# Score matmuls of the attention units: zero-padded two-head product split into two 64-row products, with a new layout of scores in PSUM banks 2 and 3

A Trainium2 kernel in raw Bass, reviewed for correctness before it was run.

## The reference

~~~python
import math
import jax, jax.numpy as jnp
from jax import lax
import numpy as np
D_MODEL = 1024
BATCH = 1
SEQ = 256
DEPTH = 1
PLE_DIM = 256
HEAD_DIM = 64
NSA_HEADS = 8
NSA_KV_GROUPS = 2
NSA_GROUP_SIZE = NSA_HEADS // NSA_KV_GROUPS
NSA_CMP_LEN = 32
NSA_CMP_STRIDE = 16
NSA_SLC_BLOCK = 64
NSA_SLC_TOPK = 16
NSA_LOCAL_BLOCKS = 2
NSA_WINDOW = 512
DSA_HEADS = 8
IDX_HEADS = 8
IDX_DIM = 32
DSA_TOPK_MAX = 256
Q_BLOCK = 128
REL_BUCKETS = 32
REL_MAX_EXACT = 16
REL_MAX_DIST = 128
N_EXPERTS = 32
TOP_K = 4
D_FF = 1024
SWIGLU_LIMIT = 7.0
SWIGLU_ALPHA = 1.702
MOE_ROWS = 256
EPS = 1e-6
NEG_INF = -1e30
NSA_W = NSA_HEADS * HEAD_DIM
DSA_W = DSA_HEADS * HEAD_DIM
IN_SPLITS = (NSA_W, 6 * NSA_KV_GROUPS * HEAD_DIM, 3 * NSA_HEADS, DSA_W, DSA_W, DSA_W,
             IDX_HEADS * IDX_DIM, IDX_DIM, IDX_HEADS, D_MODEL, D_MODEL)
D_IN = sum(IN_SPLITS)
kernel_name = "hybrid_nsa_dsa_moe_block"
def rmsnorm(x, g):
    xf = x.astype(jnp.float32)
    y = xf * lax.rsqrt(jnp.mean(xf * xf, axis=-1, keepdims=True) + EPS)
    return (y * g.astype(jnp.float32)).astype(x.dtype)
def rel_bucket(dist):
    n = jnp.maximum(dist, 0)
    nf = jnp.maximum(n, 1).astype(jnp.float32)
    large = REL_MAX_EXACT + (jnp.log(nf / REL_MAX_EXACT) / math.log(REL_MAX_DIST / REL_MAX_EXACT)
                             * (REL_BUCKETS - REL_MAX_EXACT)).astype(jnp.int32)
    large = jnp.minimum(large, REL_BUCKETS - 1)
    return jnp.where(n < REL_MAX_EXACT, n, large)
def masked_softmax(logits, mask):
    logits = jnp.where(mask, logits.astype(jnp.float32), NEG_INF)
    m = jnp.max(logits, axis=-1, keepdims=True)
    e = jnp.where(mask, jnp.exp(logits - m), 0.0)
    return e / jnp.maximum(jnp.sum(e, axis=-1, keepdims=True), 1e-30)
def split_cols(z, sizes):
    out, o = [], 0
    for s in sizes:
        out.append(z[..., o:o + s])
        o += s
    return out
def nsa_mixer(q, kv, gate_logits, pe_ck, w_ck1, w_ck2, pe_cv, w_cv1, w_cv2, g_q, g_k, rel_tab):
    B, S, _ = q.shape
    G, R, dh = NSA_KV_GROUPS, NSA_GROUP_SIZE, HEAD_DIM
    q = rmsnorm(q.reshape(B, S, G, R, dh), g_q) * (dh ** -0.5)
    kv = kv.reshape(B, S, 6, G, dh)
    k_cmp_raw, v_cmp_raw, k_slc, v_slc, k_win, v_win = [kv[:, :, j] for j in range(6)]
    n_cmp = (S - NSA_CMP_LEN) // NSA_CMP_STRIDE + 1
    cmp_start = jnp.arange(n_cmp) * NSA_CMP_STRIDE
    cmp_tok = cmp_start[:, None] + jnp.arange(NSA_CMP_LEN)[None, :]
    cmp_end = cmp_start + NSA_CMP_LEN - 1
    def compress(z, pe, w1, w2):
        zb = z[:, cmp_tok] + pe[None, None, :, None, :]
        hdn = jax.nn.silu(jnp.einsum('bclgd,lde->bcge', zb, w1))
        return jnp.einsum('bcge,ed->bcgd', hdn, w2)
    k_cmp = rmsnorm(compress(k_cmp_raw, pe_ck, w_ck1, w_ck2), g_k)
    v_cmp = compress(v_cmp_raw, pe_cv, w_cv1, w_cv2)
    n_slc = S // NSA_SLC_BLOCK
    slc_start = jnp.arange(n_slc) * NSA_SLC_BLOCK
    overlap = jnp.maximum(
        jnp.minimum(cmp_start[:, None] + NSA_CMP_LEN, slc_start[None, :] + NSA_SLC_BLOCK)
        - jnp.maximum(cmp_start[:, None], slc_start[None, :]), 0).astype(jnp.float32) / NSA_CMP_LEN
    n_sel = min(NSA_SLC_TOPK, n_slc)
    n_ar = jnp.arange(n_slc)
    k_slc = rmsnorm(k_slc, g_k).transpose(0, 2, 1, 3)
    v_slc = v_slc.transpose(0, 2, 1, 3)
    pad = ((0, 0), (0, 0), (NSA_WINDOW, 0), (0, 0))
    k_win = jnp.pad(rmsnorm(k_win, g_k).transpose(0, 2, 1, 3), pad)
    v_win = jnp.pad(v_win.transpose(0, 2, 1, 3), pad)
    gates = jax.nn.sigmoid(gate_logits.astype(jnp.float32)).astype(q.dtype).reshape(B, S, G, R, 3)
    tab = rel_tab.reshape(REL_BUCKETS, G, R).transpose(1, 2, 0)
    b_ix = jnp.arange(B)[:, None, None, None]
    g_ix = jnp.arange(G)[None, :, None, None]
    g5 = jnp.arange(G)[None, :, None, None, None]
    r5 = jnp.arange(R)[None, None, :, None, None]
    def block(blk):
        t0 = blk * Q_BLOCK
        t = t0 + jnp.arange(Q_BLOCK)
        qb = lax.dynamic_slice_in_dim(q, t0, Q_BLOCK, axis=1)
        gb = lax.dynamic_slice_in_dim(gates, t0, Q_BLOCK, axis=1)
        mask_c = cmp_end[None, :] <= t[:, None]
        lc = (jnp.einsum('btgrd,bcgd->bgrtc', qb, k_cmp).astype(jnp.float32)
              + tab[:, :, rel_bucket(t[:, None] - cmp_end[None, :])])
        pc = masked_softmax(lc, mask_c)
        o_c = jnp.einsum('bgrtc,bcgd->btgrd', pc.astype(v_cmp.dtype), v_cmp)
        imp = jnp.einsum('bgrtc,cn->bgtn', pc, overlap)
        cur = t // NSA_SLC_BLOCK
        valid = slc_start[None, :] <= t[:, None]
        forced = valid & ((n_ar[None, :] == 0) | (n_ar[None, :] > cur[:, None] - NSA_LOCAL_BLOCKS))
        score = jnp.where(forced, jnp.inf, jnp.where(valid, imp, -jnp.inf))
        _, sel = lax.top_k(score, n_sel)
        tok = (sel[..., None] * NSA_SLC_BLOCK + jnp.arange(NSA_SLC_BLOCK)).reshape(
            B, G, Q_BLOCK, n_sel * NSA_SLC_BLOCK)
        ks = k_slc[b_ix, g_ix, tok]
        vs = v_slc[b_ix, g_ix, tok]
        ls = (jnp.einsum('btgrd,bgtkd->bgrtk', qb, ks).astype(jnp.float32)
              + tab[g5, r5, rel_bucket(t[:, None] - tok)[:, :, None]])
        ps = masked_softmax(ls, (tok <= t[:, None])[:, :, None])
        o_s = jnp.einsum('bgrtk,bgtkd->btgrd', ps.astype(vs.dtype), vs)
        kw = lax.dynamic_slice_in_dim(k_win, t0, Q_BLOCK + NSA_WINDOW, axis=2)
        vw = lax.dynamic_slice_in_dim(v_win, t0, Q_BLOCK + NSA_WINDOW, axis=2)
        s = t0 - NSA_WINDOW + jnp.arange(Q_BLOCK + NSA_WINDOW)
        d = t[:, None] - s[None, :]
        mask_w = (d >= 0) & (d < NSA_WINDOW) & (s[None, :] >= 0)
        lw = jnp.einsum('btgrd,bgsd->bgrts', qb, kw).astype(jnp.float32) + tab[:, :, rel_bucket(d)]
        pw = masked_softmax(lw, mask_w)
        o_w = jnp.einsum('bgrts,bgsd->btgrd', pw.astype(vw.dtype), vw)
        o = gb[..., 0:1] * o_c + gb[..., 1:2] * o_s + gb[..., 2:3] * o_w
        return o.reshape(B, Q_BLOCK, NSA_W)
    out = lax.map(block, jnp.arange(S // Q_BLOCK))
    return out.transpose(1, 0, 2, 3).reshape(B, S, NSA_W)
def dsa_mixer(q, k, v, iq, ik, iw, g_q, g_k, rel_tab):
    B, S, _ = q.shape
    H, dh = DSA_HEADS, HEAD_DIM
    q = rmsnorm(q.reshape(B, S, H, dh), g_q) * (dh ** -0.5)
    k = rmsnorm(k.reshape(B, S, H, dh), g_k)
    v = v.reshape(B, S, H, dh)
    iq = iq.reshape(B, S, IDX_HEADS, IDX_DIM) * (IDX_DIM ** -0.5)
    iw = iw * (IDX_HEADS ** -0.5)
    n_keep = min(DSA_TOPK_MAX, S // 4)
    s_ar = jnp.arange(S)
    b_ix = jnp.arange(B)[:, None, None]
    def block(blk):
        t0 = blk * Q_BLOCK
        t = t0 + jnp.arange(Q_BLOCK)
        qi = lax.dynamic_slice_in_dim(iq, t0, Q_BLOCK, axis=1)
        wi = lax.dynamic_slice_in_dim(iw, t0, Q_BLOCK, axis=1)
        idx_score = jnp.einsum('bth,bths->bts', wi.astype(jnp.float32),
                               jax.nn.relu(jnp.einsum('bthd,bsd->bths', qi, ik).astype(jnp.float32)))
        idx_score = jnp.where(s_ar[None, :] <= t[:, None], idx_score, -jnp.inf)
        _, sel = lax.top_k(idx_score, n_keep)
        kg = k[b_ix, sel]
        vg = v[b_ix, sel]
        qb = lax.dynamic_slice_in_dim(q, t0, Q_BLOCK, axis=1)
        dist = t[:, None] - sel
        logits = (jnp.einsum('bthd,btkhd->bhtk', qb, kg).astype(jnp.float32)
                  + jnp.moveaxis(rel_tab[rel_bucket(dist)], -1, 1))
        pr = masked_softmax(logits, (dist >= 0)[:, None])
        o = jnp.einsum('bhtk,btkhd->bthd', pr.astype(vg.dtype), vg)
        return o.reshape(B, Q_BLOCK, DSA_W)
    out = lax.map(block, jnp.arange(S // Q_BLOCK))
    return out.transpose(1, 0, 2, 3).reshape(B, S, DSA_W)
def moe_ffn(h, w_r, b_r, w1, b1, w2, b2):
    B, S, D = h.shape
    N = B * S
    hf = h.reshape(N, D)
    logits = (hf @ w_r + b_r).astype(jnp.float32)
    top_val, top_idx = lax.top_k(logits, TOP_K)
    top_w = jax.nn.softmax(top_val, axis=-1)
    e_flat = top_idx.reshape(-1)
    tok_flat = jnp.repeat(jnp.arange(N, dtype=jnp.int32), TOP_K)
    w_flat = top_w.reshape(-1)
    order = jnp.argsort(e_flat)
    e_sorted, tok_sorted, w_sorted = e_flat[order], tok_flat[order], w_flat[order]
    counts = jnp.bincount(e_flat, length=N_EXPERTS)
    padded = (counts + MOE_ROWS - 1) // MOE_ROWS * MOE_ROWS
    pad_end = jnp.cumsum(padded)
    pad_start = pad_end - padded
    start = jnp.cumsum(counts) - counts
    dest = pad_start[e_sorted] + jnp.arange(N * TOP_K) - start[e_sorted]
    n_chunks = -(-(N * TOP_K) // MOE_ROWS) + N_EXPERTS
    P = n_chunks * MOE_ROWS
    row_tok = jnp.full((P,), N, jnp.int32).at[dest].set(tok_sorted)
    row_w = jnp.zeros((P,), jnp.float32).at[dest].set(w_sorted)
    chunk_e = jnp.minimum(jnp.searchsorted(pad_end, jnp.arange(n_chunks) * MOE_ROWS, side='right'),
                          N_EXPERTS - 1)
    h_pad = jnp.concatenate([hf, jnp.zeros((1, D), hf.dtype)], axis=0)
    def expert_rows(args):
        tok, e = args
        xe = h_pad[tok]
        gu = xe @ w1[e] + b1[e]
        gate = jnp.minimum(gu[:, :D_FF], SWIGLU_LIMIT)
        lin = jnp.clip(gu[:, D_FF:], -SWIGLU_LIMIT, SWIGLU_LIMIT)
        act = (lin + 1) * gate * jax.nn.sigmoid(SWIGLU_ALPHA * gate)
        return act @ w2[e] + b2[e]
    rows = lax.map(expert_rows, (row_tok.reshape(n_chunks, MOE_ROWS), chunk_e))
    rows = rows.reshape(P, D) * row_w[:, None].astype(rows.dtype)
    y = jax.ops.segment_sum(rows, row_tok, num_segments=N + 1)[:N]
    return y.reshape(B, S, D)
def setup_inputs(seed: int = 0) -> dict:
    key = jax.random.key(seed)
    ks = jax.random.split(key, 32)
    f32 = jnp.float32
    def nrm(k, shape, fan_in):
        return jax.random.normal(k, shape, f32) * (fan_in ** -0.5)
    def gain(k, shape):
        return 1.0 + 0.1 * jax.random.normal(k, shape, f32)
    L, dh = DEPTH, HEAD_DIM
    return {
        "x": jax.random.normal(ks[0], (BATCH, SEQ, D_MODEL), f32),
        "p": jax.random.normal(ks[1], (DEPTH, BATCH, SEQ, PLE_DIM), f32),
        "w_in": nrm(ks[2], (L, D_MODEL, D_IN), D_MODEL),
        "g_mix": gain(ks[3], (L, D_MODEL)),
        "g_q_nsa": gain(ks[4], (L, dh)),
        "g_k_nsa": gain(ks[5], (L, dh)),
        "g_q_dsa": gain(ks[6], (L, dh)),
        "g_k_dsa": gain(ks[7], (L, dh)),
        "pe_ck": 0.5 * jax.random.normal(ks[8], (L, NSA_CMP_LEN, dh), f32),
        "w_ck1": nrm(ks[9], (L, NSA_CMP_LEN, dh, dh), NSA_CMP_LEN * dh),
        "w_ck2": nrm(ks[10], (L, dh, dh), dh),
        "pe_cv": 0.5 * jax.random.normal(ks[11], (L, NSA_CMP_LEN, dh), f32),
        "w_cv1": nrm(ks[12], (L, NSA_CMP_LEN, dh, dh), NSA_CMP_LEN * dh),
        "w_cv2": nrm(ks[13], (L, dh, dh), dh),
        "w_branch_a": nrm(ks[14], (L, NSA_W, D_MODEL), NSA_W),
        "w_branch_b": nrm(ks[15], (L, DSA_W, D_MODEL), DSA_W),
        "w_out": nrm(ks[16], (L, D_MODEL, D_MODEL), D_MODEL),
        "rel_bias": 0.5 * jax.random.normal(ks[17], (REL_BUCKETS, NSA_HEADS + DSA_HEADS), f32),
        "g_ffn": gain(ks[18], (L, D_MODEL)),
        "w_router": nrm(ks[19], (L, D_MODEL, N_EXPERTS), D_MODEL),
        "b_router": 0.01 * jax.random.normal(ks[20], (L, N_EXPERTS), f32),
        "w_e1": nrm(ks[21], (L, N_EXPERTS, D_MODEL, 2 * D_FF), D_MODEL),
        "b_e1": 0.01 * jax.random.normal(ks[22], (L, N_EXPERTS, 2 * D_FF), f32),
        "w_e2": nrm(ks[23], (L, N_EXPERTS, D_FF, D_MODEL), D_FF),
        "b_e2": 0.01 * jax.random.normal(ks[24], (L, N_EXPERTS, D_MODEL), f32),
        "g_ple": gain(ks[25], (L, D_MODEL)),
        "w_ple": nrm(ks[26], (L, PLE_DIM, D_MODEL), PLE_DIM),
        "w_ple_gate": nrm(ks[27], (L, D_MODEL, D_MODEL), D_MODEL),
    }
def reference(x, p, w_in, g_mix, g_q_nsa, g_k_nsa, g_q_dsa, g_k_dsa, pe_ck, w_ck1, w_ck2,
              pe_cv, w_cv1, w_cv2, w_branch_a, w_branch_b, w_out, rel_bias, g_ffn, w_router,
              b_router, w_e1, b_e1, w_e2, b_e2, g_ple, w_ple, w_ple_gate):
    rel_nsa = rel_bias[:, :NSA_HEADS]
    rel_dsa = rel_bias[:, NSA_HEADS:]
    for i in range(DEPTH):
        h = rmsnorm(x, g_mix[i])
        z = h @ w_in[i]
        nq, nkv, ngate, dq, dk, dv, iq, ik, iw, ga, gb = split_cols(z, IN_SPLITS)
        o_a = nsa_mixer(nq, nkv, ngate, pe_ck[i], w_ck1[i], w_ck2[i], pe_cv[i], w_cv1[i], w_cv2[i],
                        g_q_nsa[i], g_k_nsa[i], rel_nsa)
        o_b = dsa_mixer(dq, dk, dv, iq, ik, iw, g_q_dsa[i], g_k_dsa[i], rel_dsa)
        merged = (jax.nn.sigmoid(ga) * (o_a @ w_branch_a[i])
                  + jax.nn.sigmoid(gb) * (o_b @ w_branch_b[i]))
        x = x + merged @ w_out[i]
        x = x + moe_ffn(rmsnorm(x, g_ffn[i]), w_router[i], b_router[i],
                        w_e1[i], b_e1[i], w_e2[i], b_e2[i])
        x = x + jax.nn.sigmoid(rmsnorm(x, g_ple[i]) @ w_ple_gate[i]) * (p[i] @ w_ple[i])
    return x
_drawn_inputs = setup_inputs
def setup_inputs(seed=0):
    import zlib
    import numpy as np
    out = dict(_drawn_inputs(seed))
    spreads = {}
    factors = {'b_router': 2.967, 'b_e1': 8.0, 'b_e2': 8.0, 'g_ple': 3.34}
    for name, (base, spread) in spreads.items():
        noise = np.random.default_rng([zlib.crc32(name.encode()), seed]).standard_normal(out[name].shape)
        drawn = base * np.exp(spread * noise) if base else spread * noise
        out[name] = __import__('jax').numpy.asarray(drawn.astype(out[name].dtype))
    for name, factor in factors.items():
        out[name] = (out[name] * factor).astype(out[name].dtype)
    return out
~~~

## The kernel before

This version passed the check below.

Parts that the change does not touch are left out, as marked.

~~~python
import math
from contextlib import ExitStack
import numpy as np
import concourse.bass as bass
from concourse import mybir
F32 = mybir.dt.float32
BF16 = mybir.dt.bfloat16
I32 = mybir.dt.int32
ALU = mybir.AluOpType
ACT = mybir.ActivationFunctionType
AX = mybir.AxisListType
P = 128
SEQ, DM = 256, 1024
TT = SEQ // P
KT = DM // P
DH, HEADS, GROUPS, HPG = 64, 8, 2, 4
CMP_LEN, CMP_STRIDE = 32, 16
NCMP = (SEQ - CMP_LEN) // CMP_STRIDE + 1
CMP_SEEN = [(P * (t + 1) - CMP_LEN) // CMP_STRIDE + 1 for t in range(TT)]
IH, ID = 8, 32
KEEP = 64
BUCKETS, MAX_EXACT, MAX_DIST = 32, 16, 128
NE, TOPK, DFF = 32, 4, 1024
LIMIT, ALPHA = 7.0, 1.702
EPS = 1e-6
NEG = -1e30
BLOCKED, TAKEN = -3e38, -3.4e38
PLE = 256
SLOTS = 64
ROUNDS = SEQ // SLOTS
PIECES = 6
PLE_AFTER = 5
NS = 10
ROUND = 5
GATE_SLOTS = [(NE * PIECES + i) % NS for i in range(2)]
PAIRS = NS // 2
WHOLE = range(NS + 8, NE * PIECES - 6)
UP = 4
PAIR = NE - 2
GENERAL_AT = PAIR * PIECES
IN_ORDER = [(e, i) for e in range(PAIR) for i in range(PIECES)]
IN_ORDER += [(e, i) for e in (PAIR, PAIR + 1) for i in range(UP)] + [(e, i) for e in (PAIR, PAIR + 1) for i in range(UP, PIECES)]
RUN = 4
RUN2 = 8
HALF_RUN, HALF_RUN2 = RUN // 2, RUN2 // 2
O_NQ, O_KV, O_NG, O_DQ, O_DK, O_DV, O_IQ, O_IK, O_IW, O_GA = 0, 512, 1280, 1304, 1816, 2328, 2840, 3096, 3128, 3136
ZW = O_GA
CHUNKS = [(O_IQ, O_GA - O_IQ), (O_DQ, 512), (O_DK, 512), (O_NQ, 512), (O_KV, 512), (O_KV + 512, O_DQ - O_KV - 512),
          (O_DV, 512), (O_GA, 512), (O_GA + 512, 512), (O_GA + 1024, 512), (O_GA + 1536, 512)]
NZ = len(CHUNKS)
C_IX, C_DQ, C_DK, C_NQ, C_N1, C_N2, C_DV, C_G = range(8)
ORDER = ["T:G", "T:X0", "T:X1", "T:X2", "T:X3", "Z0", "ER", "Z1", "T:IX0", "T:IX1", "Z2", "I", "T:DQ0", "T:DQ1", "Z3",
         "T:DK0", "T:DK1", "Z4", "T:NQ0", "T:NQ1", "Z5", "Z6 0 0:8", "T:K0", "T:K1", "Z6 1 0:4", "T:R0", "T:R1", "T:PE", "Z6 1 4:8"]
UNITS = [("dsa", t, j) for t in (0, 1) for j in range(4)] + [(b, t, j) for t in (0, 1) for j in range(4) for b in ("slc", "win")]
NU = len(UNITS)
STEPS = NU + 4
STAGE_AT = {1: "HID", 5: "CMPKV", 7: "T:KC", 8: "T:CS"}
HIDDEN_AT, KEYS_AT, NORMED_AT, C_SOFT = 3, 5, 6, 9
C_AFTER = 8
# ... lines 60 to 65 left out
XBANK = [5, 6, 7, 4]
WARM = 28
TJOBS = [x for x in ORDER if x.startswith("T:") and not x.startswith("T:X")]
# ... lines 69 to 73 left out
NT = len(TJOBS)
LATE = [(c, t, k) for c in range(C_G, NZ) for t in range(TT) for k in range(KT)]
LATE_OF = []
for _u in range(STEPS):
    _n = 3 if _u < 16 else 1 if _u < NU else 2
    LATE_OF.append(LATE[:_n])
    LATE = LATE[_n:]
assert not LATE
WBUF = [0, 1, 2, 0, 1, 2, 0, 1, 0, 2, 3]
NITEM = 16
GATED = [(0, 0, 512), (0, 512, 512), (1, 0, 512), (1, 512, 256), (1, 768, 256)]
def item_of(u):
    return u if u < 8 else 8 + (u - 8) // 2
def block_kernel(nc, io, out):
    ctx = ExitStack()
    with ctx:
        def sb(name, words):
            return ctx.enter_context(nc.sbuf_tensor(name, [P, words], F32))
        def sem(name):
            return ctx.enter_context(nc.semaphore(name))
# ... lines 94 to 100 left out
        ps = [ctx.enter_context(nc.psum_tensor(f"ps{b}", [P, 512], F32)) for b in range(8)]
# ... lines 102 to 138 left out
        S = m(TT, SLOTS, dt=BF16)
# ... lines 140 to 152 left out
        PT = w(2, 4, P)
# ... lines 154 to 182 left out
        L = ring[:, 22528:24576].rearrange("p (b h s) -> p b h s", b=4, h=2)
# ... lines 184 to 218 left out
        ERW = 384
        er_dram = nc.dram_tensor("rel_rows", [16, ERW], F32).ap()
        er_rep = nc.dram_tensor("rel_rows_repeated", [16, P, ERW], F32).ap()
# ... lines 222 to 253 left out
        NORMS = [("dq", O_DQ, 8, 2, DH ** -0.5), ("dk", O_DK, 8, 3, 1.0), ("nq", O_NQ, 8, 0, DH ** -0.5),
                 ("ks", O_KV + 256, 2, 1, 1.0), ("kw", O_KV + 512, 2, 1, 1.0)]
        NORM_CHUNK = [C_DQ, C_DK, C_NQ, C_N1, C_N2]
# ... lines 257 to 300 left out
        def expert_pe(te, a, finish=None):
# ... lines 302 to 380 left out
            def last_pair(it, where):
# ... lines 382 to 395 left out
                for h in range(2):
# ... lines 397 to 400 left out
                    for c in range(2):
                        for r in range(HALF_RUN2):
                            for n in range(2):
                                o = r * DM + n * 512 + c * 256
                                l = mm((Lb, G)[c][n * SLOTS:(n + 1) * SLOTS, 0:256], actT_last[:, r, h * SLOTS:(h + 1) * SLOTS],
                                       slots[at][:, o:o + 256], start=h == 0 and r == 0, stop=h == 1 and r == HALF_RUN2 - 1)
                        if h == 1:
                            l.then_inc(w2_last, 1)
                te.wait_ge(s["wst_ready"], it + 3)
                for c in range(2):
                    te.wait_ge(oe_copied, c + 1)
                    for t in range(TT):
                        for n in range(2):
                            h = slice(n * SLOTS, (n + 1) * SLOTS)
                            l = mm(ps[4 + 2 * t + n][:, c * 256:(c + 1) * 256], wST_last[h, t * P:(t + 1) * P], oe_last[h, c * 256:(c + 1) * 256],
                                   start=False, stop=False, skip_group_check=True)
                        if c == 1:
                            l.then_inc(y_last, 1)
# ... lines 419 to 445 left out
        def ple_pe(te):
            mm, tr = nc.tensor.matmul, nc.tensor.transpose
            te.wait_ge(ld_p, 16)
            for k in range(2):
                for t in range(TT):
                    l = tr(ps[3][:, k * SEQ + t * P:k * SEQ + (t + 1) * P], pin[:, t, k * P:(k + 1) * P], ident)
            l.then_inc(pl_ps, 1)
            te.wait_ge(pl_ev, 1)
            te.wait_ge(ld_ple, 16)
            for i in range(4):
# ... lines 456 to 458 left out
                for k in range(2):
                    l = mm(ps[(0, 1, 3, 2)[i]][:, :], pT[:, k, t * P:(t + 1) * P], wple[:, k, n:n + 512], start=k == 0, stop=k == 1)
                l.then_inc(pl_ps, 1)
        def ple_act(sc):
# ... lines 463 to 471 left out
        def expert_act(sc, a):
# ... lines 473 to 476 left out
            def visit(it):
                sc.wait_ge(s["gc_ready"], it + 1)
                nc.scalar.activation(sg, gc, ACT.Sigmoid, scale=ALPHA).then_inc(s["sig_ready"], 1)
                sc.wait_ge(s["wst_ps"], it + (1 + a["pre"]))
                nc.scalar.copy(wST, ps[3][:, 0:TT * P]).then_inc(s["wst_ready"], 1)
# ... lines 482 to 485 left out
            if a is first:
# ... lines 487 to 494 left out
                sc.wait_ge(s["gc_ready"], PAIR + 1)
                nc.scalar.activation(sg, gc, ACT.Sigmoid, scale=ALPHA).then_inc(s["sig_ready"], 1)
                sc.wait_ge(s["wst_ps"], PAIR + 2)
                nc.scalar.copy(wST, ps[3][:, 0:TT * P]).then_inc(s["wst_ready"], 1)
                sc.wait_ge(s["at_ps"], PAIR + 1)
                nc.scalar.copy(actT.rearrange("p j t -> p (j t)"), ps[3][:, :]).then_inc(s["at_ready"], 1)
                sc.wait_ge(s["gc_ready"], PAIR + 2)
                nc.scalar.activation(sg, gc, ACT.Sigmoid, scale=ALPHA).then_inc(s["sig_ready"], 1)
                sc.wait_ge(s["wst_ps"], PAIR + 3)
                nc.scalar.copy(wST_last, ps[3][:, 0:TT * P]).then_inc(s["wst_ready"], 1)
# ... lines 505 to 518 left out
        def expert_dve(ve, a):
# ... lines 520 to 551 left out
            if a is first:
# ... lines 553 to 560 left out
                with ve.Fori(PAIR, NE - 1) as it:
                    visit(it)
                weigh(slice(NE - 1, NE))
                glu(NE - 1, NE * PIECES - 4)
            else:
                ve.wait_ge(flushed, 1)
                d.memset(oe, 0.0).then_inc(s["out_ready"], 1)
                d.memset(wST, 0.0).then_inc(s["wst_ready"], 1)
                one_hot(slice(col, col + 1))
                ve.wait_ge(first["s"]["sel_ready"], PAIR + 1)
                pick(slice(0, 1))
                ve.wait_ge(s["xe_ps"], 1)
                take_rows()
                with ve.Fori(0, a["visits"]) as it:
                    visit(it)
                ve.wait_ge(y_done, 1)
                one_hot(slice(PAIR, PAIR + 1))
                ve.wait_ge(s["xe_ps"], a["visits"] + 2)
                take_rows()
                pick(slice(PAIR, PAIR + 1))
                d.memset(oe, 0.0).then_inc(restored, 1)
        x3_ready, x3_right, p_sq, p_rs, p_ps, p_act, p_dve, g_ps, g_sig, g_used, o_ready, st_out = (
            sem(n) for n in ("x3_ready", "x3_right", "p_sq", "p_rs", "p_ps", "p_act", "p_dve", "g_ps", "g_sig", "g_used", "o_ready", "st_out"))
        def largest(eng):
            eng.wait_ge(ranks_taken, 1)
            return eng.value_load(cmaxi[0:1, 0:1], min_val=0, max_val=SEQ)
        with nc.Block() as block:
            @block.sync
# ... lines 589 to 676 left out
            def _(pool):
# ... lines 678 to 688 left out
                g.memset(P32, 0.0).then_inc(zeroed, 1)
                def rsqrt(dst, src, scale, done):
                    ch(g.tensor_scalar(dst, src, scale, EPS, ALU.mult, ALU.add))
                    n = src.shape
                    e = half[0:n[0], 0:int(np.prod(n[1:]))]
# ... lines 694 to 704 left out
                for n in range(2):
                    pool.wait_ge(n_var, n + 1)
                    rsqrt(v16, r16, 1.0 / DH, n_rs)
                    if n == 0:
                        pool.wait_ge(st_rep, 16)
                        pool.dma_start(bias, bass.AP(tensor=er_rep.tensor, offset=P - 1,
                                                     ap=[[ERW - 1, P], [P * ERW, 16], [1, SEQ]])).then_inc(ld_bias, 16)
                pool.wait_ge(i_used, 6)
                for t in range(TT):
# ... lines 714 to 749 left out
            def _(sc):
# ... lines 751 to 756 left out
                def tjob(name):
# ... lines 758 to 760 left out
                    t = int(name[-1]) if name[-1].isdigit() else 0
                    tc = slice(t * P, (t + 1) * P)
                    kind = name[2:].rstrip("0123456789")
                    if kind == "G":
# ... lines 765 to 796 left out
                def stage_act(stage):
                    if stage.startswith("T:"):
                        tjob(stage)
                    elif stage == "HID":
                        sc.wait_ge(h_ps, 1)
                        a.activation(hsg, ps[7][:, 0:30], ACT.Exp, scale=-1.0).then_inc(h_exp, 1)
                    elif stage == "CMPKV":
                        sc.wait_ge(kc_copied, 1)
# ... lines 805 to 809 left out
                def x_columns(t):
                    sc.wait_ge(xt_ps, t + 1)
                    for i in range(2):
                        k = 2 * t + i
                        l = a.activation(hTv[:, k, :], ps[XBANK[t]][:, i * SEQ:(i + 1) * SEQ], ACT.Copy, scale=gT[:, k:k + 1])
                    l.then_inc(x_act, 1)
                for stage in ORDER:
# ... lines 817 to 824 left out
                    elif stage[0] == "Z":
                        c, parts = product(stage)
                        o, n = CHUNKS[c]
                        for t in [t for t, ks in parts if ks[-1] == KT - 1]:
                            sc.wait_ge(z_ps, 2 * c + t + 1)
                            src = ps[2 * (c % 2) + t][:, 0:n]
                            if c == 0 and t == 0:
                                sc.wait_ge(x_rs, 1)
                            a.activation(z[:, t, o:o + n], src, ACT.Copy, scale=rs[:, t:t + 1]).then_inc(z_ev, 1)
                        if c == C_N2:
                            sc.wait_ge(z_ev, 2 * c + 2)
# ... lines 836 to 862 left out
                def late_copies(u):
                    for c, t, k in LATE_OF[u]:
                        if k == KT - 1:
                            o = CHUNKS[c][0] - O_GA
                            sc.wait_ge(st_er, 16)
                            sc.wait_ge(z_ps, 2 * c + t + 1)
                            a.activation(gates[:, t, o:o + 512], ps[t][:, :], ACT.Copy, scale=rs[:, t:t + 1]).then_inc(z_ev, 1)
                for u in range(STEPS):
                    if u < NU:
# ... lines 872 to 904 left out
                def hi(t):
                    sc.wait_ge(f_rs, t + 1)
                    for n in range(2):
                        c = slice(n * 512, (n + 1) * 512)
                        a.activation(hp[:, 0, t, c], x[:, t, c], ACT.Copy, scale=rs[:, t:t + 1]).then_inc(h0_ready, 1)
                def mid(t):
                    for n in range(2):
                        sc.wait_ge(xr_ready, 2 * t + n + 1)
                        c = slice(n * 512, (n + 1) * 512)
                        a.copy(hp[:, 1, t, c], xr[t][:, c]).then_inc(h0_ready, 1)
                for n in range(3):
# ... lines 916 to 919 left out
                merged_copy(3)
                def b1_part(i, rows):
                    sc.wait_ge(b1_sub, i + 2)
                    a.copy(b1p[rows], b1f[rows]).then_inc(b1_cast, 1)
                x_copy(0)
                x_copy(1)
                hi(0)
                b1_part(0, slice(0, 2 * NE))
                mid(0)
                x_copy(2)
                b1_part(1, slice(NE, 2 * NE))
                x_copy(3)
                hi(1)
# ... lines 933 to 939 left out
                for t in range(TT):
                    sc.wait_ge(p_ps, 2 * t + 2)
                    for k in range(4):
                        l = a.activation(x3T[:, 4 + k, t * P:(t + 1) * P], ps[2 * t + 1][:, k * P:(k + 1) * P], ACT.Copy, scale=gT[:, 12 + k:13 + k])
                    l.then_inc(p_act, 1)
                sc.wait_ge(p_rs, 2)
                for i, (t, n, w_) in enumerate(GATED):
                    sc.wait_ge(g_ps, i + 1)
                    if i >= 2:
                        sc.wait_ge(o_ready, i - 1)
                    a.activation(sgate[:, i % 2, 0:w_], ps[4 + i % 4][:, 0:w_], ACT.Sigmoid, scale=rs[:, t:t + 1]).then_inc(g_sig, 1)
            @block.vector
            def _(ve):
# ... lines 953 to 955 left out
                for t in (1, 3):
                    ve.wait_ge(xt_ps, t + 1)
                    for i in range(2):
                        k = 2 * t + i
                        l = d.tensor_scalar(hTv[:, k, :], ps[XBANK[t]][:, i * SEQ:(i + 1) * SEQ], gT[:, k:k + 1], None, ALU.mult)
                    l.then_inc(x_dve, 1)
                ve.wait_ge(ld_x, 16)
                ve.wait_ge(ld_xb, 16)
                for t in range(TT):
                    l = d.tensor_tensor_reduce(out=xn[:, t, :], in0=x[:, t, :], in1=x[:, t, :], scale=1.0, scalar=0.0,
                                               op0=ALU.mult, op1=ALU.add, accum_out=ssx[:, t:t + 1])
                l.then_inc(x_sq, 1)
# ... lines 968 to 1007 left out
                for i in range(6):
                    ve.wait_ge(i_rl, i + 1)
                    if i < 4:
                        parts = [(1, 4 * (i // 2) + 2 * (i % 2) + r, rl[:, i % 2, r * SEQ:(r + 1) * SEQ], SEQ) for r in range(2)]
                    else:
                        parts = [(0, 4 * (i - 4) + r, rl[:, i % 2, r * P:(r + 1) * P], P) for r in range(4)]
# ... lines 1014 to 1044 left out
                for kv in range(2):
                    for q in range(2):
                        for hf in range(2):
                            h = slice(q * DH, (q + 1) * DH)
                            src = rawT[h, kv].rearrange("p g (c l q) -> p l g c q", l=8, q=2)[:, :, :, hf:hf + NCMP, q]
                            pe = peT[h, kv, hf * 8:(hf + 1) * 8].unsqueeze(2).unsqueeze(3).to_broadcast([DH, 8, 2, NCMP])
                            l = d.tensor_tensor(zb[h, kv, hf * 8:(hf + 1) * 8].rearrange("p l (g c) -> p l g c", g=2), src, pe, ALU.add)
                l.then_inc(zb_ready, 1)
                def mark(ins):
                    ch.n += 1
                    ins.then_inc(dve_ch, 1)
                    return ch.n
                def compressed():
                    ve.wait_ge(t_ev, TJOBS.index("T:CS") + 1)
                    lv = [cL[:, t, :, 0:CMP_SEEN[t]] for t in range(TT)]
                    for t in range(TT):
                        n, o = CMP_SEEN[t], P * (1 - t) + CMP_LEN - 1
                        for g in range(2):
                            src = csb[:, t, :].rearrange("p (j g c) -> p g j c", j=4, g=2)[:, g, :, 0:n]
                            bv = bias[:, 4 * g:4 * g + 4, o:o + (n - 1) * CMP_STRIDE + 1:CMP_STRIDE]
                            l = mark(d.tensor_tensor(cL[:, t, 4 * g:4 * g + 4, 0:n], src, bv, ALU.add))
                    ve.wait_ge(dve_ch, l)
                    for t in range(TT):
                        l = mark(d.tensor_reduce(cst[:, t, 0, :], lv[t], AX.X, ALU.max))
                    ve.wait_ge(dve_ch, l)
                    ch(d.tensor_scalar(cst[:, :, 1, :], cst[:, :, 0, :], NEG / 10, None, ALU.max))
                    for t in range(TT):
                        d.tensor_tensor(lv[t], lv[t], bc(cst[:, t, 1, :], CMP_SEEN[t]), ALU.subtract).then_inc(c_log, 1)
                def compressed_end():
                    lv = [cL[:, t, :, 0:CMP_SEEN[t]] for t in range(TT)]
                    ve.wait_ge(c_exp, 2)
                    for t in range(TT):
                        l = mark(d.tensor_reduce(cst[:, t, 2, :], lv[t], AX.X, ALU.add))
                    ve.wait_ge(dve_ch, l)
                    ch(d.tensor_scalar(cst[:, :, 2, :], cst[:, :, 2, :], 1e-30, None, ALU.max))
                    ch(d.reciprocal(cst[:, :, 3, :], cst[:, :, 2, :]))
                    ch(d.tensor_tensor(cst[:, :, 3, :], cst[:, :, 3, :], gsig[:, :, 0:24:3], ALU.mult))
                    for t in range(TT):
                        d.tensor_tensor(P32[:, t, :, 0:CMP_SEEN[t]], lv[t], bc(cst[:, t, 3, :], CMP_SEEN[t]), ALU.mult).then_inc(c_ready, 1)
                ve.wait_ge(ld_bias, 16)
                for u in range(NU + 2):
                    v = u - 2
                    if v >= 0:
                        kp, tp, jp = UNITS[v]
                        rp = rcp[:, v % 4, :]
                        ve.wait_ge(s_exp, v + 1)
                        last = mark(d.tensor_scalar(rp, ssum[:, v % 4, :], 1e-30, None, ALU.max))
                    for h in range(2):
                        if u < NU:
                            kind, t, j = UNITS[u]
                            n, o = P * (t + 1), P * (1 - t)
                            if h == 0:
                                ve.wait_ge(s_ps, u + 1)
                                if kind == "dsa":
                                    ve.wait_ge(bd_ready, u + 1)
                                if u == 2:
                                    ve.wait_ge(h_ps, 1)
                                if u >= 4:
                                    ve.wait_ge(t_ps, TJOBS.index(f"U{u - 4}") + 1)
                            b = Bd[u % 2][:, h, 0:n] if kind == "dsa" else bias[:, 4 * h + j, o:o + n]
                            top = mark(d.tensor_tensor_reduce(out=L[:, u % 4, h, 0:n], in0=ps[2 + u % 2][:, h * n:(h + 1) * n], in1=b, scale=1.0,
                                                              scalar=NEG * 10, op0=ALU.add, op1=ALU.max, accum_out=mx[:, u % 4, h:h + 1]))
                        if v >= 0 and h == 0:
                            ve.wait_ge(dve_ch, last)
                            last = mark(d.reciprocal(rp, rp))
                    if v >= 0 and kp != "dsa":
                        b = 1 if kp == "slc" else 2
                        ve.wait_ge(dve_ch, last)
                        last = mark(d.tensor_tensor(rp, rp, gsig[:, tp, 3 * jp + b:3 * jp + b + 13:12], ALU.mult))
                    if u < NU:
                        ve.wait_ge(dve_ch, top)
                        d.tensor_scalar(nmx[:, u % 4, :], mx[:, u % 4, :], -1.0, None, ALU.mult).then_inc(s_log, 1)
                    if v >= 0:
                        n = P * (tp + 1)
                        ve.wait_ge(dve_ch, last)
                        for h in range(2):
                            l = d.tensor_scalar(L[:, v % 4, h, 0:n], L[:, v % 4, h, 0:n], rp[:, h:h + 1], None, ALU.mult)
                        l.then_inc(s_prob, 1)
                    if u == HIDDEN_AT:
                        ve.wait_ge(h_exp, 1)
                        ch(d.tensor_scalar(hsg, hsg, 1.0, None, ALU.add))
                        ch(d.reciprocal(hsg, hsg))
                        ch(d.tensor_tensor(hid, hsg, ps[7][:, 0:30], ALU.mult))
                        ve.wait_ge(zeroed, 1)
                        for g in range(2):
                            l = d.tensor_copy(hid4[DH:P, g, :, 0:NCMP], bm(hid[DH:P, g * NCMP:(g + 1) * NCMP], 4))
                        l.then_inc(hid_ready, 1)
                    if u == KEYS_AT:
                        ve.wait_ge(kc_ps, 1)
                        d.tensor_copy(kcs[0:NCMP], ps[6][0:NCMP, 0:2 * DH].rearrange("p (g e) -> p g e", g=2)).then_inc(kc_copied, 1)
                        ve.wait_ge(kc_copied, 1)
                        kc = kcs[0:NCMP]
                        ch(d.tensor_tensor(kcq[0:NCMP], kc, kc, ALU.mult))
                        d.tensor_reduce(ckr[0:NCMP, 2:4], kcq[0:NCMP], AX.X, ALU.add).then_inc(n_var, 1)
                    if u == NORMED_AT:
                        ve.wait_ge(n_rs, 6)
                        ch(d.tensor_tensor(kcq[0:NCMP], kc, bc(ckr[0:NCMP, 0:2], DH), ALU.mult))
                        d.tensor_tensor(kcs[0:NCMP], kcq[0:NCMP], bm(gqk[0:NCMP, 1, :], 2), ALU.mult).then_inc(kcn_ready, 1)
                    if u == C_SOFT:
                        compressed()
                    if u == C_SOFT + 1:
                        compressed_end()
                for i in range(4):
                    t, n = i // 2, (i % 2) * 512
                    ve.wait_ge(pr_ps, i + 1)
                    ve.wait_ge(gates_ready, t + 1)
# ... lines 1151 to 1156 left out
                def b1_first():
                    ve.wait_ge(ld_b1, 48)
                    d.tensor_copy(b1p, b1f).then_inc(b1_sub, 1)
                    ve.wait_ge(b1_sub, 1)
                def b1_rest(i, rows):
                    if i:
                        ve.wait_ge(b1_cast, i)
                    d.tensor_tensor(b1f[rows], b1f[rows], b1p[rows], ALU.subtract).then_inc(b1_sub, 1)
                ve.wait_ge(ld_route, 32)
                d.tensor_tensor(wr, wr, bc(gT[:, 16:24], NE), ALU.mult).then_inc(wr_ready, 1)
                def add(i):
                    t, c = i // 2, slice((i % 2) * 512, (i % 2 + 1) * 512)
                    ve.wait_ge(wo_ps, i + 1)
                    d.tensor_tensor(x[:, t, c], ps[(i + 2) % 4][:, :], x[:, t, c], ALU.add).then_inc(x2_ready, 1)
                def square(i):
                    t, c = i // 2, slice((i % 2) * 512, (i % 2 + 1) * 512)
                    ve.wait_ge(x2_ready, i + 1)
                    l = d.tensor_tensor_reduce(out=xr[t][:, c], in0=x[:, t, c], in1=x[:, t, c], scale=1.0 / DM,
                                               scalar=EPS if i % 2 == 0 else sm2[:, t, 0:1],
                                               op0=ALU.mult, op1=ALU.add, accum_out=sm2[:, t, 0:1] if i % 2 == 0 else ssx[:, t:t + 1])
# ... lines 1177 to 1180 left out
                def remainder(t, n):
                    c = slice(n * 512, (n + 1) * 512)
                    ve.wait_ge(h0_ready, 4 * t + n + 1)
                    d.scalar_tensor_tensor(xr[t][:, c], x[:, t, c], rs[:, t:t + 1], hp[:, 0, t, c], ALU.mult, ALU.subtract).then_inc(xr_ready, 1)
                def last_part(t, n):
                    c = slice(n * 512, (n + 1) * 512)
                    ve.wait_ge(h0_ready, 4 * t + 2 + n + 1)
                    d.tensor_tensor(hp[:, 2, t, c], xr[t][:, c], hp[:, 1, t, c], ALU.subtract).then_inc(hp_ready, 1)
# ... lines 1189 to 1199 left out
                b1_first()
                b1_rest(0, slice(0, 2 * NE))
                remainder(0, 0)
                remainder(0, 1)
                add(2)
                square(2)
                b1_rest(1, slice(NE, 2 * NE))
                last_part(0, 0)
                last_part(0, 1)
# ... lines 1209 to 1226 left out
                ve.wait_ge(b1_cast, 2)
                pick_expert(first["s"], slice(0, 1))
                ve.wait_ge(first["s"]["xe_ps"], 1)
                take_expert_rows(first["s"])
# ... lines 1231 to 1259 left out
                for t in range(TT):
                    l = d.tensor_tensor_reduce(out=xn3[:, t, :], in0=x3[:, t, :], in1=x3[:, t, :], scale=1.0, scalar=0.0,
                                               op0=ALU.mult, op1=ALU.add, accum_out=ssx[:, t:t + 1])
                l.then_inc(p_sq, 1)
# ... lines 1264 to 1269 left out
            def _(te):
                mm, tr = nc.tensor.matmul, nc.tensor.transpose
                te.wait_ge(pool_ch, 1)
                for _ in range(WARM):
                    mm(ps[7][0:SLOTS, 0:64], half, half, start=True, stop=True)
                te.wait_ge(ld_const, 16 * 4)
                def tbank(n):
# ... lines 1277 to 1279 left out
                def tjob(name):
# ... lines 1281 to 1312 left out
                    elif kind == "CS":
                        te.wait_ge(t_ev, TJOBS.index("T:KC") + 1)
                        te.wait_ge(v4_ready, 1)
                        for q in range(TT):
                            for j in range(4):
                                l = mm(b[:, q * P + j * 32:q * P + (j + 1) * 32], qaT[:, j, q * P:(q + 1) * P],
                                       kcZ.rearrange("p g c -> p (g c)"), start=True, stop=True)
                    elif kind == "C":
                        te.wait_ge(c_ready, t + 1)
# ... lines 1322 to 1324 left out
                def x_columns(t):
# ... lines 1326 to 1328 left out
                    for i in range(2):
                        for q in range(TT):
                            l = tr(ps[XBANK[t]][:, i * SEQ + q * P:i * SEQ + (q + 1) * P], x[:, q, (2 * t + i) * P:(2 * t + i + 1) * P], ident)
                    l.then_inc(xt_ps, 1)
                for stage in ORDER:
# ... lines 1334 to 1337 left out
                    elif stage[0] == "Z":
# ... lines 1339 to 1344 left out
                        for t, ks in parts:
                            for k in ks:
                                if c == 0 and t == 0 and k % 2 == 0:
                                    te.wait_ge((x_act, x_dve)[k // 2 % 2], k // 4 + 1)
                                l = mm(ps[2 * (c % 2) + t][:, 0:n], hTv[:, k, t * P:(t + 1) * P], wv[:, k, :], start=k == 0, stop=k == KT - 1)
                            if ks[-1] == KT - 1:
                                l.then_inc(z_ps, 1)
                    elif stage == "ER":
                        te.wait_ge(ld_tab, 48)
                        mm(ps[6][0:16, 0:384], tab, onehot, start=True, stop=True).then_inc(er_ps, 1)
                    elif stage == "I":
                        te.wait_ge(t_ev, TJOBS.index("T:IX1") + 1)
                        for i in range(6):
                            if i == 1:
                                te.wait_ge(er_sb, 1)
                            if i >= 2:
                                te.wait_ge(i_rl, i - 1)
                            if i < 4:
                                lhs, rhs = iqT[:, i // 2, P:2 * P], ikZ[:, 2 * (i % 2):2 * (i % 2) + 2, :]
                            else:
                                lhs, rhs = iqT[:, i - 4, 0:P], ikZ[:, :, 0:P]
                            mm(ps[7 - i % 2][:, :], lhs, rhs, start=True, stop=True).then_inc(i_ps, 1)
                def stage_pe(stage):
                    if stage.startswith("T:"):
                        tjob(stage)
                    elif stage == "HID":
                        te.wait_ge(ld_ck, 32)
                        te.wait_ge(zb_ready, 1)
                        te.wait_ge(i_rl, 6)
                        for l2 in range(16):
                            for kv in range(2):
                                l = mm(ps[7][kv * DH:(kv + 1) * DH, 0:30], wck1[:, kv, l2, :], zb[:, kv, l2, :], start=l2 == 0, stop=l2 == 15)
                        l.then_inc(h_ps, 1)
                    elif stage == "CMPKV":
                        te.wait_ge(hid_ready, 1)
                        te.wait_ge(o_ev, 1)
                        for g in range(2):
                            mm(ps[6][0:NCMP, g * DH:(g + 1) * DH], hid[0:DH, g * NCMP:(g + 1) * NCMP], ck2w[0:DH, :], start=True, stop=True)
                        for g in range(2):
                            l = mm(ps[6][:, (2 + g) * DH:(3 + g) * DH], hid4[DH:P, g].rearrange("p j c -> p (j c)"), ck2w[DH:P, :], start=True, stop=True)
                        l.then_inc(kc_ps, 1)
                def scores(u):
                    kind, t, j = UNITS[u]
                    n = P * (t + 1)
                    if u < 2:
                        te.wait_ge(z_ev, 2 * (C_G - 1))
                    else:
                        te.wait_ge(s_log, u - 1)
                    q, k = {"dsa": (qdT, kZd[:, j]), "slc": (qaT, kZs), "win": (qaT, kZw)}[kind]
                    mm(ps[2 + u % 2][:, 0:2 * n], q[:, j, t * P:(t + 1) * P], k[:, :, 0:n], start=True, stop=True).then_inc(s_ps, 1)
                def flip(u):
                    t = UNITS[u][1]
                    b = tbank(TJOBS.index(f"U{u}"))
                    te.wait_ge(s_prob, u + 1)
                    for h in range(2):
                        for s in range(t + 1):
                            l = tr(b[:, (h * (t + 1) + s) * P:(h * (t + 1) + s + 1) * P], L[:, u % 4, h, s * P:(s + 1) * P], ident)
                    l.then_inc(t_ps, 1)
                def values(u):
                    kind, t, j = UNITS[u]
                    i = item_of(u)
                    te.wait_ge(t_ev, TJOBS.index(f"U{u}") + 1)
                    if i >= 2:
                        te.wait_ge(o_ev, i - 1)
                    if u == 2:
                        te.wait_ge(kc_copied, 1)
                        te.wait_ge(v4_ready, 1)
                    dst = [ps[6 + i % 2][h * DH:(h + 1) * DH, 0:P] for h in range(2)]
                    if kind == "slc":
                        for h in range(2):
                            mm(dst[h], V4[:, h, j, :], PcT[:, t, h, :], start=True, stop=False)
                    for s_ in range(t + 1):
                        for h in range(2):
                            o = {"dsa": O_DV + (2 * j + h) * DH, "slc": O_KV + 3 * P + h * DH, "win": O_KV + 5 * P + h * DH}[kind]
                            l = mm(dst[h], z[:, s_, o:o + DH], PT[:, u % 2, h * (t + 1) + s_, :], start=kind == "dsa" and s_ == 0,
                                   stop=kind != "slc" and s_ == t)
                    l.then_inc(o_ps, 1)
                def late(c, t, k):
                    if t == 0 and k == 0:
                        te.wait_ge(ld_w[WBUF[c]], 16 * WBUF[0:c + 1].count(WBUF[c]))
                    if k == 0:
                        te.wait_ge(z_ev, 2 * c + t - 1)
                    l = mm(ps[t][:, :], hTv[:, k, t * P:(t + 1) * P],
                           wbuf[:, WBUF[c] * 4096 + k * 512:WBUF[c] * 4096 + (k + 1) * 512], start=k == 0, stop=k == KT - 1)
                    if k == KT - 1:
                        l.then_inc(z_ps, 1)
                for u in range(STEPS):
                    if u < NU:
                        scores(u)
                    if u in STAGE_AT:
                        stage_pe(STAGE_AT[u])
                    if 3 <= u < NU + 3:
                        flip(u - 3)
                        if u - 3 == C_AFTER:
                            tjob("T:C0")
# ... lines 1440 to 1447 left out
                def branch(i):
# ... lines 1449 to 1453 left out
                    for m_ in range(2):
                        for j in range(4):
                            l = mm(ps[2 - 2 * (i % 2) + m_][:, :], oTv[:, m_, j, t * P:(t + 1) * P], (wa, wb)[m_][:, j, n:n + 512], start=j == 0, stop=j == 3)
                    l.then_inc(pr_ps, 1)
                def half_rows(src, n, at, cols):
# ... lines 1459 to 1463 left out
                def merged_rows(n):
                    te.wait_ge(pr_used, n + 1)
                    half_rows(merged, n, n, lambda k: slice(k * P, (k + 1) * P))
                def w_out(i, ks=range(KT)):
                    t, n = i // 2, (i % 2) * 512
# ... lines 1469 to 1471 left out
                    for k in ks:
                        l = mm(ps[(i + 2) % 4][:, :], hTv[:, k, t * P:(t + 1) * P], wo[i % 2][:, k, :], start=k == 0, stop=k == KT - 1)
                    if ks[-1] == KT - 1:
                        l.then_inc(wo_ps, 1)
# ... lines 1476 to 1478 left out
                def router(t, ks):
                    te.wait_ge(t_ev, NT + 4 + 2 * t + (ks[-1] // 4 + 1))
                    for k in ks:
                        l = mm(ps[2 + t][:, 0:NE], xT[t][:, k, :], wr[:, k, :], start=k == 0, stop=k == KT - 1)
                    if ks[-1] == KT - 1:
                        l.then_inc(rt_ps, 1)
# ... lines 1485 to 1513 left out
                rk = ps[0][:, 0:2 * NE]
                mm(rk[:, 0:2 * NE], tri_ones[:, 0, :], Mb.rearrange("p t e -> p (t e)"), start=True, stop=False, skip_group_check=True)
                mm(rk[:, NE:2 * NE], tri_ones[:, 1, :], Mb[:, 0, :], start=False, stop=True, skip_group_check=True).then_inc(rk_ps, 1)
                for t in range(TT):
                    l = mm(ps[3][:, 0:NE], tri_ones[:, 1, :], Mb[:, t, :], start=t == 0, stop=t == TT - 1)
                l.then_inc(rk_ps, 1)
                take_x2(te, 1, 0)
# ... lines 1521 to 1525 left out
                def gate(i):
# ... lines 1527 to 1529 left out
                    for k in range(KT):
                        if k % 4 == 0:
                            te.wait_ge(ld_ple_gate[k // 4], 16)
                            te.wait_ge((p_dve, p_act)[k // 4], t + 1)
                        l = mm(ps[4 + i % 4][:, 0:w_], x3T[:, k, t * P:(t + 1) * P], wple_g[k // 4][:, k % 4, n:n + w_], start=k == 0, stop=k == KT - 1)
                    l.then_inc(g_ps, 1)
                def last_stage():
# ... lines 1537 to 1563 left out
INS = ["x", "p", "w_in", "g_mix", "g_q_nsa", "g_k_nsa", "g_q_dsa", "g_k_dsa", "pe_ck", "w_ck1", "w_ck2", "pe_cv", "w_cv1", "w_cv2",
       "w_branch_a", "w_branch_b", "w_out", "rel_bias", "g_ffn", "w_router", "b_router", "w_e1", "b_e1", "w_e2", "b_e2", "g_ple",
       "w_ple", "w_ple_gate"]
def kernel(**inputs):
# ... lines 1568 to 1572 left out
    io = {n: nc.dram_tensor(f"in_{n}", a.shape, mybir.dt.from_np(a.dtype), kind="ExternalInput").ap() for n, a in arrays.items()}
    out = nc.dram_tensor("out_0", (1, SEQ, DM), F32, kind="ExternalOutput").ap()
# ... lines 1575 to 1578 left out
~~~

## The change

Each attention unit used to compute the scores of two heads with one 128-row matmul against a zero-padded key tile, so half of the multiplied rows were zeros. The change issues one 64-row matmul per head, on row groups 0 and 64 of the array, so that the two can run side by side and each streams only `n` columns. Concurrent row tiles that write the same partitions need different PSUM banks, so head `h` goes to `ps[2 + h]`. Consecutive units alternate between the two 256-column halves of those banks, and the Vector engine's bias-and-max pass reads from the new places.

~~~diff
--- before.py
+++ after.py
@@ -1101,9 +1101,9 @@
                                     ve.wait_ge(h_ps, 1)
                                 if u >= 4:
                                     ve.wait_ge(t_ps, TJOBS.index(f"U{u - 4}") + 1)
                             b = Bd[u % 2][:, h, 0:n] if kind == "dsa" else bias[:, 4 * h + j, o:o + n]
-                            top = mark(d.tensor_tensor_reduce(out=L[:, u % 4, h, 0:n], in0=ps[2 + u % 2][:, h * n:(h + 1) * n], in1=b, scale=1.0,
+                            top = mark(d.tensor_tensor_reduce(out=L[:, u % 4, h, 0:n], in0=ps[2 + h][:, u % 2 * SEQ:u % 2 * SEQ + n], in1=b, scale=1.0,
                                                               scalar=NEG * 10, op0=ALU.add, op1=ALU.max, accum_out=mx[:, u % 4, h:h + 1]))
                         if v >= 0 and h == 0:
                             ve.wait_ge(dve_ch, last)
                             last = mark(d.reciprocal(rp, rp))
@@ -1390,9 +1390,12 @@
                         te.wait_ge(z_ev, 2 * (C_G - 1))
                     else:
                         te.wait_ge(s_log, u - 1)
                     q, k = {"dsa": (qdT, kZd[:, j]), "slc": (qaT, kZs), "win": (qaT, kZw)}[kind]
-                    mm(ps[2 + u % 2][:, 0:2 * n], q[:, j, t * P:(t + 1) * P], k[:, :, 0:n], start=True, stop=True).then_inc(s_ps, 1)
+                    for h in range(2):
+                        rows, o = slice(h * DH, (h + 1) * DH), u % 2 * SEQ
+                        l = mm(ps[2 + h][:, o:o + n], q[rows, j, t * P:(t + 1) * P], k[rows, h, 0:n], start=True, stop=True)
+                    l.then_inc(s_ps, 1)
                 def flip(u):
                     t = UNITS[u][1]
                     b = tbank(TJOBS.index(f"U{u}"))
                     te.wait_ge(s_prob, u + 1)
~~~

## The check

The check is the build for the chip, then a run in the instruction-level simulator with its race detector on. The run must end, and the outputs must be finite and agree with the reference within bounds. The ways it can end:

A. it passes
B. a data race: two accesses to the same memory (SBUF, PSUM or DRAM) that nothing orders, a PSUM bank conflict among them
C. a semaphore race: a wait that different increments can meet, or an increment or clear that is not ordered with a wait and can change what the wait sees
D. deadlock or hang: instructions wait on each other for ever, whether the build finds the cycle, the simulator stops, or the run times out
E. NaN or inf turns up in an output or on the way
F. wrong values: finite, but they differ from the reference by more than the check allows
G. a read of memory that was never written or still holds another tile's data, or an access out of bounds
H. the build refuses the kernel: no space, an operand or instruction that the hardware rules do not allow, or a check of the builder such as low-precision accumulation
I. the chip stops the program with an error

## The review, before the run

**Operands and values.** `q[rows, j, ...]` and `k[rows, h, 0:n]` both start at partition 0 or 64. The compressed-value matmul already uses that form with `hid4[DH:P, g]` and `ck2w[DH:P, :]`, so the build should accept it. The old product over 128 rows worked because `k[:, h]` is zero outside rows `h*DH:(h+1)*DH`. Dropping the zero rows leaves the same sums. Head order agrees with `bias[:, 4 * h + j]` and with `values`.

**Bounds.** `o` is 0 or 256 and `n` is 128 or 256, so `o + n <= 512`, inside one bank. The reader's slice `ps[2 + h][:, u % 2 * SEQ:u % 2 * SEQ + n]` names exactly the columns written.

**Written-bits.** Every matmul has `start=True, stop=True`. A start clears the bits of its bank but no data, and nothing accumulates there. This is safe.

**Counts.** `s_ps` still rises by one per unit, on the `h == 1` matmul. Matmuls complete in order, so `ve.wait_ge(s_ps, u + 1)` covers both heads. `s_log` is unchanged. No deadlock and no semaphore race comes from this.

**First use.** Unit 0 now touches `ps[3]` as well as `ps[2]`. Both were last used by odd chunk 5. The wait `te.wait_ge(z_ev, 2 * (C_G - 1))` is for 12, which covers both copies of that chunk.

**The two row tiles.** They write banks 2 and 3, so they do not collide with each other.

**Reuse between units, PE against DVE.** This place deserves the least trust. The wait for unit `u >= 2` is still `te.wait_ge(s_log, u - 1)`, which says that units 0 to `u - 2` have been read. It says nothing about unit `u - 1`.

Under the old layout that was enough. Unit `u` wrote bank `2 + u % 2`, and unit `u - 1` was being read from the other bank.

Under the new layout every unit writes both banks and only the column half alternates. Take `u = 5`:
- The PE waits for `s_log >= 4`, so units 0 to 3 are finished. It then writes `ps[2][:, 256:...]` and `ps[3][:, 256:...]`.
- The DVE is in iteration 4. It has passed `s_ps >= 5` and runs its two `tensor_tensor_reduce` instructions on `ps[2][:, 0:n]` and `ps[3][:, 0:n]`.

The bytes are disjoint, but bank and partitions are the same: all four quadrants of banks 2 and 3.

Other waits do not close the gap. Between `scores(4)` and `scores(5)`, the PE runs `flip(1)`, which needs only `s_prob >= 2`, given in DVE iteration 3. `values` and `late` depend on still earlier units or on ACT copies. Units 0 and 1 are looser: `scores(1)` has no `s_log` wait at all, while the DVE may read unit 0 once `s_ps` is 1 and `bd_ready` is 1.

The Trainium skill's PSUM page says that a TensorE write and a VectorE access to one bank and quadrant at the same time is a collision even on disjoint columns, with wrong reads and an error status. It says to guard by bank and quadrant, not by address. The rest of the kernel keeps to this. ACT's "CMPKV" stage waits for `kc_copied`, the DVE's copy out of `ps[6]`, before its own work. `late` waits for the previous copy out of `ps[t]`. `values` alternates whole banks.

A cure that keeps the split would wait for `s_log >= u`, at the cost of the overlap. Another would give alternate units their own pair of banks, if two more were free.

**What could make it pass.** If the detector compared only byte ranges, the column halves would be disjoint and the values right. Scheduling luck could also keep the accesses apart in time, but over 24 units no semaphore guarantees it.

Chances: A 0.14, B 0.78, C 0.01, D 0.01, E 0.01, F 0.02, G 0.01, H 0.01, I 0.01.

Forecast: B.

## The result

The version failed with a data race.

~~~text
PsumBankConflict: PSUM bank conflict (core 0): DVE READ(ps2) and the earlier PE WRITE(ps2) both use PSUM bank 2, partitions 0-31, and nothing orders them: the earlier instruction is PE instruction #218 and engine DVE is only synchronized with PE instructions through #214. Two engines may not access one 2048-byte PSUM bank within the same 32-partition quadrant at the same time, reads included and whether or not their bytes overlap (here partitions 0-127 on PE and 0-127 on DVE): the bank is one single-ported RAM per partition and the hardware does not arbitrate. On trn2 the NEFF runs to completion and NRT reports TRAINIUM_NC_ERROR_TYPE_PSUM_COLLISION (NRT_EXEC_COMPLETED_WITH_ERR, code 1004), a colliding read can return corrupted data and a colliding Activation or DVE write is mostly dropped; measured for every pairing of a PE write, an Activation read or write and a DVE read or write in one block, clean across quadrants and across banks. Order the two with a semaphore wait, or put them on different banks. (neuron-cc's scheduler fences such pairs, in a pass concourse does not run; Tile serializes the accesses to each PSUM bank.)
Prior Instruction I-2372 :  PE Matmult wait:S[z_ev]>=12 out=[dt.float32@ps2_set+256:[[512, 128], [1, 128]]] in=[dt.float32@ring_set+13952:[[24576, 64], [1, 128]], dt.float32@ring_set+11648:[[24576, 64], [1, 128]]] start_tensor_calc=True stop_tensor_calc=True tile_size=(64, 128) tile_position=(0, 0) 
Current Instruction I-1231 : DVE TENSOR_TENSOR_REDUCE_ADD_MAX wait:S[bd_ready]>=1 out=[dt.float32@ring_set+22528:[[24576, 128], [1, 128]], dt.float32@ring_set+20836:[[24576, 128], [1, 1]]] in=[dt.float32@ps2_set:[[512, 128], [1, 128]], dt.float32@ring_set+19072:[[24576, 128], [1, 128]], -10000000000000000000000000000000, 1] isa_opcode=174 verify=True op_name=TENSOR_TENSOR_REDUCE_ADD_MAX rd1_en=True subdim=0 shape=CustomDveShape.TTSS imm2=0.0 row=2 perf_max=0 stateful=False 
~~~

## The repair

A later version passed the same check. Against the failing version:

~~~diff
--- before.py
+++ after.py
@@ -1096,19 +1096,19 @@
                             if h == 0:
                                 ve.wait_ge(s_ps, u + 1)
                                 if kind == "dsa":
                                     ve.wait_ge(bd_ready, u + 1)
                                 if u == 2:
                                     ve.wait_ge(h_ps, 1)
                                 if u >= 4:
                                     ve.wait_ge(t_ps, TJOBS.index(f"U{u - 4}") + 1)
                             b = Bd[u % 2][:, h, 0:n] if kind == "dsa" else bias[:, 4 * h + j, o:o + n]
-                            top = mark(d.tensor_tensor_reduce(out=L[:, u % 4, h, 0:n], in0=ps[2 + h][:, u % 2 * SEQ:u % 2 * SEQ + n], in1=b, scale=1.0,
+                            top = mark(d.tensor_tensor_reduce(out=L[:, u % 4, h, 0:n], in0=ps[2 + h][:, 0:n], in1=b, scale=1.0,
                                                               scalar=NEG * 10, op0=ALU.add, op1=ALU.max, accum_out=mx[:, u % 4, h:h + 1]))
                         if v >= 0 and h == 0:
                             ve.wait_ge(dve_ch, last)
                             last = mark(d.reciprocal(rp, rp))
                     if v >= 0 and kp != "dsa":
                         b = 1 if kp == "slc" else 2
                         ve.wait_ge(dve_ch, last)
                         last = mark(d.tensor_tensor(rp, rp, gsig[:, tp, 3 * jp + b:3 * jp + b + 13:12], ALU.mult))
                     if u < NU:
@@ -1380,26 +1380,26 @@
                         te.wait_ge(o_ev, 1)
                         for g in range(2):
                             mm(ps[6][0:NCMP, g * DH:(g + 1) * DH], hid[0:DH, g * NCMP:(g + 1) * NCMP], ck2w[0:DH, :], start=True, stop=True)
                         for g in range(2):
                             l = mm(ps[6][:, (2 + g) * DH:(3 + g) * DH], hid4[DH:P, g].rearrange("p j c -> p (j c)"), ck2w[DH:P, :], start=True, stop=True)
                         l.then_inc(kc_ps, 1)
                 def scores(u):
                     kind, t, j = UNITS[u]
                     n = P * (t + 1)
-                    if u < 2:
+                    if u == 0:
                         te.wait_ge(z_ev, 2 * (C_G - 1))
                     else:
-                        te.wait_ge(s_log, u - 1)
+                        te.wait_ge(s_log, u)
                     q, k = {"dsa": (qdT, kZd[:, j]), "slc": (qaT, kZs), "win": (qaT, kZw)}[kind]
                     for h in range(2):
-                        rows, o = slice(h * DH, (h + 1) * DH), u % 2 * SEQ
-                        l = mm(ps[2 + h][:, o:o + n], q[rows, j, t * P:(t + 1) * P], k[rows, h, 0:n], start=True, stop=True)
+                        rows = slice(h * DH, (h + 1) * DH)
+                        l = mm(ps[2 + h][:, 0:n], q[rows, j, t * P:(t + 1) * P], k[rows, h, 0:n], start=True, stop=True)
                     l.then_inc(s_ps, 1)
                 def flip(u):
                     t = UNITS[u][1]
                     b = tbank(TJOBS.index(f"U{u}"))
                     te.wait_ge(s_prob, u + 1)
                     for h in range(2):
                         for s in range(t + 1):
                             l = tr(b[:, (h * (t + 1) + s) * P:(h * (t + 1) + s + 1) * P], L[:, u % 4, h, s * P:(s + 1) * P], ident)
                     l.then_inc(t_ps, 1)
~~~

## Which parts matter

Each of these was run through the same check:

- only the part of the repair at lines 1105 to 1105 (from `top = mark(d.tensor_tensor_reduce(out=L[:, u % 4, h, 0:n], in0=ps[2 + `) of the failing version: failed with a data race, as before
- only the part of the repair at lines 1389 to 1396 (from `if u < 2:`) of the failing version: gave wrong values ("output 0 (1, 256, 1024): relative error 1.635e-01 (under 2e-2 is asked for); farthest at (0, 1, 649): 0.6358258128166199 for 2.9544806480407715")

## Why

**The fault.** The score matmuls moved from one bank per unit to two banks per unit, while the wait that guards them stayed the same. Before, unit `u` wrote only `ps[2 + u % 2]`. While the DVE read unit `u - 1`, the PE wrote the other bank, so `te.wait_ge(s_log, u - 1)`, and no such wait for the first two units, was enough. After the change, head `h` of every unit goes to `ps[2 + h]`, and only the column offset `o = ... u % 2 * SEQ` alternates. Consecutive units therefore share both banks and all 128 partitions.

**How the message arises.** The two instructions can be identified by their operands.

- The DVE instruction waits for `S[bd_ready]>=1`, writes `ring_set+22528` (the start of `L`) and reads `ps2_set` from column 0, 128 columns. That is unit 0, head 0.
- The PE instruction waits for `S[z_ev]>=12` and writes `ps2_set+256`, 128 columns, with `tile_position=(0, 0)`. The wait belongs to `if u < 2:` (2 * (7 - 1) = 12), and offset 256 means an odd unit. That is unit 1, head 0.

The PE finishes both heads of unit 0, raises `s_ps` to 1 and goes on to `scores(1)`, which waits only for `z_ev`. The DVE needs `s_ps >= 1` and `bd_ready >= 1`, and neither says anything about unit 1's matmul. The tool states this as "engine DVE is only synchronized with PE instructions through #214" against "PE instruction #218". Columns 0-127 and 256-383 do not overlap, but the rule is per bank and quadrant. Later units have the same gap: `s_log >= u - 1` leaves unit `u - 1` unread. The tool stopped at its first report, so no run shows those.

**The repair.** What removes the race is `if u == 0:` together with `te.wait_ge(s_log, u)`. The DVE raises `s_log` for a unit only after `ve.wait_ge(dve_ch, top)`, where `top` is the mark of the second head's reduction. So `s_log >= u` means units 0 to `u - 1` have been read from both banks, and only then does unit `u` write. Unit 0 keeps the `z_ev` wait for the copies out of the earlier chunks. Unit 1 inherits that wait through the PE's program order. This is a real ordering, so it cures the fault. Its price is that the PE can no longer compute a unit's scores while the DVE reads the previous unit's.

The column edits, `0:n` in the matmul and in the reduction, do not order anything. They drop an alternation that the new wait makes needless, and the two sides must change together.

**What the part runs decide.** Changing only the reader's columns left the data race. Changing only the PE side (wait and columns) gave wrong values, with no race reported. The wait had done its work, but the DVE still read odd units from column 256, which no score matmul writes any more. By the code shown, those columns hold finite leftovers of the products of chunks 3 and 5, which went to `ps[2]` and `ps[3]`.

**Not settled.** No run has the new wait with the old alternating columns kept on both sides. By the code that would be a smaller repair: it orders the banks and both sides agree on the columns. It was not run. No timing is shown, so whether the split into two 64-row matmuls still pays after the lost overlap is unknown.

## On a chip

Yes, it could do harm: the Trainium skill's PSUM page says that a TensorE write and a VectorE read in one bank and quadrant at the same time raise a collision error (status 1004), and that colliding reads mostly return wrong data, disjoint columns included. Whether the two would overlap in time on a given run is not shown, since no run was made on a chip; the code leaves them free to.

## The review in hindsight

The review was right in letter and cause. The deciding step was to compare who shares a bank before and after the change: "Under the new layout every unit writes both banks and only the column half alternates", set against a wait that "says nothing about unit `u - 1`". It also named the pair that the tool reported first, in "`scores(1)` has no `s_log` wait at all", although its worked example was unit 5 against unit 4. Its first suggested cure, `s_log >= u`, is the wait in the repair that passed.

There is one small flaw. Under what could make the version pass, it listed "Scheduling luck" that keeps the accesses apart in time. The message judges by ordering: it says that "nothing orders them" and names the PE instruction through which the DVE is synchronized. It states no overlap in time. Luck of that kind deserved little of the chance left to A.

## What to carry to other kernels

When a change moves a double buffer from alternating PSUM banks to alternating columns of the same banks, recount every wait: a wait that trails by one unit covers alternate banks, but not alternate halves of one bank. Guard PSUM between engines by bank and 32-partition quadrant, disjoint bytes or not. Check the first trips separately, since they may have no reuse wait at all. When a layout is changed, change the writer's and the reader's columns together, because half of the edit can give finite wrong values instead of an error, as the writer's half alone did here.
